# Two-layer decoder with modulated norms, attention, convolution and gated feed-forward

A Trainium2 kernel in raw Bass, and a series of changes to it. Each change is traced through the code, then its result is given.

The kernel streams weight pieces through 388 units while TensorE accumulates token groups in PSUM banks 0 to 3 and uses banks 4 to 7 for transposes, attention and modulation sums. Vector adds up the modulation products as 384 `ada_op` steps, paced by `ADA_PACE`; TensorE reduces each finished job from the fifth on at the units in `ADA_REDUCE`, and the results go to `mod` and `grow`. In norms 0 to 3 TensorE transposes eight turns into PSUM, Scalar and Vector scale them into `hfs`, and each turn is split into a high and a low part in `h`. In the `SHARED` turns Vector scales the first two 128-column blocks and Scalar the last two. Every order between engines, and between dependent ops on Vector, comes from explicit semaphore counts, most of them computed from the tables at the top.

## The inputs

The reference program's inputs, by name, type and shape:

~~~text
x: float32 [1, 256, 2048]
c: float32 [1, 2048]
positions: int32 [1, 256]
ada_w: float32 [2, 2048, 12288]
ada_b: float32 [2, 12288]
norm_mix: float32 [2, 2048]
norm_ffn: float32 [2, 2048]
ab_w_in: float32 [1, 2048, 5632]
sgu_w: float32 [1, 4, 128, 128]
sgu_b: float32 [1, 4, 128]
ab_w_out: float32 [1, 2048, 2048]
conv_w_in: float32 [1, 2048, 6144]
conv_w: float32 [1, 3, 2048]
conv_w_out: float32 [1, 2048, 2048]
ffn_w_gate: float32 [2, 2048, 5632]
ffn_w_up: float32 [2, 2048, 5632]
ffn_w_down: float32 [2, 5632, 2048]
final_norm: float32 [2048]
~~~

## The kernel

This version passes the check below. Parts that the changes do not touch are left out, as marked.

~~~python
from contextlib import ExitStack
import numpy as np
import concourse.bass as bass
from concourse import mybir
F32 = mybir.dt.float32
F32R = mybir.dt.float32r
I32 = mybir.dt.int32
ALU = mybir.AluOpType
ACT = mybir.ActivationFunctionType
AX_X = mybir.AxisListType.X
P = 128
D = 2048
S = 256
KT = D // P
HEADS = 12
GROUPS = 4
D_FF = 5632
COLS = 512
SCALE = float(P) ** -0.5
EPS = 1e-6
ROPE_DIM = 32
HALF = ROPE_DIM // 2
ROPE_THETA = 500000.0
MASKED = -1e30
BRANCHES = ((128, 1), (512, 4), (2048, 16))
HALF_PI = float(np.pi / 2)
SIN_MAX = 3.1415925
TWO_PI_A = 6.28125
TWO_PI_B = round((2 * np.pi - TWO_PI_A) * 2**19) / 2**19
TWO_PI_C = 2 * np.pi - TWO_PI_A - TWO_PI_B
ROUND = 12582912.0
RAW = 8
HIGH = 6
ADA_SLOTS = 6
ADA_COLS = 1024
SH_M, SC_M, G_M, SH_F, SC_F, G_F = range(6)
U_IN, U_OUT, U_F0, U_CI, U_CO, U_F1, U_END = 0, 44, 60, 192, 240, 256, 388
PIECES = 2 * U_END
Q, K, V, SG_U, SG_V = (0, 1, 2), (3, 4, 5), (6, 7, 8), 9, 10
IN_ORDER = (0, 3, 6, 1, 4, 7, 2, 5, 8, 10, 9)
EARLY = 8
VISITS = ([(c, (0,)) for c in IN_ORDER]
          + [(c, (k,)) for k in (1, 2, 3) for c in IN_ORDER[:EARLY]]
          + [(c, (1, 2, 3)) for c in IN_ORDER[EARLY:]])
IN_UNITS = [(v, c, k) for v, (c, ks) in enumerate(VISITS) for k in ks]
LAST = {c: v for v, (c, ks) in enumerate(VISITS)}
UNIT_OF = {v: max(u for u, x in enumerate(IN_UNITS) if x[0] == v) for v in range(len(VISITS))}
VISIT_AT = {u: v for v, u in UNIT_OF.items()}
BEFORE = {v: w for v, (c, ks) in enumerate(VISITS) for w in range(v) if VISITS[w][0] == c}
SEEDED = [v for v in BEFORE if len(VISITS[v][1]) == 1]
KEPT = {c: n for n, c in enumerate((0, 3, 1, 4, 2, 5, 9, 10))}
FIRST_OF = {k: min(u for u, x in enumerate(IN_UNITS) if x[2] == k) for k in range(4)}
G_OUT = len(VISITS)
CHUNKS = 11
HALVES = (range(0, 6), range(6, 11))
FEED_UNITS = 12 * CHUNKS
F_VISITED = 4
F_UNITS = [(k, c, w) for k in range(4) for c in range(F_VISITED) for w in range(2)]
GROUP_UNITS = ([len(ks) for c, ks in VISITS] + 4 * [4] + len(F_UNITS) * [1] + (12 - 2 * F_VISITED) * [4] + 4 * [6]
# ... lines 60 to 62 left out
G_CI = G_F0 + 30 + 6 * F_VISITED
G_CO, G_F1 = G_CI + 12, G_CI + 16
GROUP_END = [sum(GROUP_UNITS[:g + 1]) - 1 for g in range(len(GROUP_UNITS))]
OUT_UNITS = ([(n, k) for k in (0, 1, 3, 2) for n in range(2)]
             + [(n, k) for n in range(2, 4) for k in range(4)])
OUT_LAST = {n: u for u, (n, k) in enumerate(OUT_UNITS)}
GROUP_END[G_OUT:G_OUT + 4] = [U_OUT + OUT_LAST[n] for n in range(4)]
GROUP_END[G_CI], GROUP_END[G_F1] = U_CI + 6, U_F1 + 6
CLOSING = {2 * u + 1: g for g, u in enumerate(GROUP_END)}
USED_TO = [0]
for _v in range(PIECES):
    USED_TO.append(USED_TO[-1] + (_v not in CLOSING))
def visited(f, c):
    return f == 0 and c < F_VISITED
# ... lines 77 to 90 left out
ADA = ([(0, SH_M, q) for q in range(4)] + [(0, G_M, n) for n in range(2)]
       + [(0, SH_F, q) for q in range(4)] + [(0, G_F, n) for n in range(2)]
       + [(1, w, n) for w in (SC_M, SH_M, SC_F, G_M, SH_F, G_F) for n in range(2)])
QUARTERS = 4
QUARTER_OF = {j: (k, q) for k, w in ((0, SH_M), (1, SH_F)) for q in range(4) for j in (ADA.index((0, w, q)),)}
GATES = ((0, G_M), (0, G_F), (1, G_M), (1, G_F))
OPS = [(j, k) for j in range(len(ADA)) for k in range(KT)]
ANGLES_AT, TRIG_AT = 3, 5
REDUCE_AT = {9: 1, 17: 2, 25: 3}
def is_row(j):
    return ADA[j][1] in (G_M, G_F)
def halves(j):
    return 1 if j in QUARTER_OF else 2
def cols_done(layer, which, n):
    j = ADA.index((layer, which, n))
    return COLS_BEFORE[j, halves(j) - 1] + 1
def rows_done(layer, which, n):
    return ROWS_BEFORE[ADA.index((layer, which, n)), 1] + 1
def norm_mod(k, layer, which, q):
    return cols_done(layer, which, q // 2 if k > 1 else q)
def norm_gain(k, q):
    return 8 + 2 * (k - 2) + q // 2 + 1 if k > 1 else 4 * k + q + 1
ADA_PACE = ((-1, KT), (8, 32), (16, 48), (24, 64), (33, 80), (42, 93), (50, 108), (U_F0 - 1, 124), (U_F0 + 19, 160), (U_F0 + 42, 192), (U_CI - 3, 284), (U_CI + 3, 286), (U_F1 - 3, 362), (U_F1 + 3, 364), (U_F1 + 24, 384), (U_END, 384))
def ada_to(u):
    for (u0, a0), (u1, a1) in zip(ADA_PACE, ADA_PACE[1:]):
        if u <= u1:
            return a0 + (a1 - a0) * (max(u, u0) - u0) // (u1 - u0)
SCORE_UNIT = (32, 33, 34, 35, 36, 37, 39, 40, 41, 42, 43, 44)
U_SG = 45
SCORE_AT = {u: n for n, u in enumerate(SCORE_UNIT)}
QK_TURNS = ((30, 0, 0, 0), (31, 0, 1, 0), (32, 0, 0, 1), (33, 0, 1, 1), (34, 1, 0, 0), (35, 1, 1, 0),
            (36, 1, 0, 1), (37, 1, 1, 1), (38, 2, 0, 0), (39, 2, 1, 0), (40, 2, 0, 1), (41, 2, 1, 1))
QK_TURNS = tuple(sorted(QK_TURNS))
QK_AT = {u: [b for b, q in enumerate(QK_TURNS) if q[0] == u] for u in range(U_SG + 2)}
QK_INDEX = {q[1:]: b for b, q in enumerate(QK_TURNS)}
BOUNDARY = [u + d for u in (U_F0, U_CI, U_F1) for d in (-2, -1, 0, 1)]
ADA_REDUCE = {}
for j in range(QUARTERS, len(ADA)):
    u = next(u for u in range(U_END) if ada_to(u) > OPS.index((j, KT - 1))) + 2
    free = [v for v in range(u, U_END) if v - 4 not in SCORE_UNIT and v not in BOUNDARY and not (is_row(j) and v - 4 in BOUNDARY)]
    ADA_REDUCE[j] = tuple(free[:halves(j)])
F_TURNS = {max(ADA_REDUCE[j][0], U_F0 + q + 1): q for j, (k, q) in QUARTER_OF.items() if k and q}
ADA_AT = {u: [(j, n) for j, at in ADA_REDUCE.items() for n, v in enumerate(at) if v == u] for u in range(U_END)}
REDUCED = [(q, 0) for q in range(QUARTERS)] + [r for u in range(U_END) for r in ADA_AT[u]]
RED_INDEX = {r: n for n, r in enumerate(REDUCED)}
ROWS_BEFORE = {r: sum(is_row(j) for j, n in REDUCED[:i]) for i, r in enumerate(REDUCED)}
COLS_BEFORE = {r: i - ROWS_BEFORE[r] for i, r in enumerate(REDUCED)}
RES = ([(G_OUT + n, n, t, n == 3) for n in range(4) for t in range(2)]
# ... lines 139 to 142 left out
       + [(gate_group(1, 10) + 2 + n, n, t, n == 3) for n in range(4) for t in range(2)])
RES_GATE = ((0, G_M), (0, G_F), (0, G_F), (1, G_M), (1, G_F), (1, G_F))
R_OUT, R_F0, R_CO, R_F1 = 0, 8, 24, 32
BY_VE = [sum(r[3] for r in RES[:i]) for i in range(len(RES) + 1)]
BY_POOL = [i - BY_VE[i] for i in range(len(RES) + 1)]
NORM_RES = (None, R_OUT, R_F0 + 8, R_CO, R_F1 + 8)
NORM_OF = {r: k for k in range(1, 5) for r in range(NORM_RES[k], NORM_RES[k] + 8)}
SHARED = [(k, i) for k in (1, 2, 3) for i in (0, 1)]
BY_SA = {}
for _k in range(4):
    for _i in range(8):
        BY_SA[_k, _i] = max(BY_SA.values(), default=0) + (2 if (_k, _i) in SHARED else 4)
def turn_bank(k, i, m):
    if k == 0:
        return 4 + i % 3
    if i < 2:
        return ((4, 4, 5, 5), (6, 6, 4, 4))[i][m]
    return (5, 6, 4)[(i - 2) % 3]
def turned_before(k, i):
    if k == 0:
        return i - 3 if i >= 3 else None
    return (None, None, 0, 1, 1, 2, 3, 4)[i]
TURNS = 5 * [[(t, q) for q in range(4) for t in range(2)]]
def reduced_by(u):
    done = [is_row(j) for v in range(u + 1) for j, n in ADA_AT[v]]
    return sum(done), len(done) - sum(done)
def heads_by(u):
    return sum(v + 4 <= u for v in SCORE_UNIT)
def acc_bank(g, t):
    return 2 * (g % 2) + t
def mod_column(layer, which, n):
    return 6 * KT * layer + KT * which + n
def decoder_kernel(nc, x_in, c_col, pos, ada_w, ada_b, g_mix, g_ffn, w_in, sgu_w, sgu_b, w_out,
                   conv_in, conv_w, conv_out, ff_gate, ff_up, ff_down, g_fin, freq_in, ident_in,
                   mask_in, out):
    with ExitStack() as ctx:
        def sb(name, shape, dt=F32):
            return ctx.enter_context(nc.sbuf_tensor(name, shape, dt))
        def sems(names):
            return [ctx.enter_context(nc.semaphore(n)) for n in names.split()]
        ARENA = 68
        sb("arena", [P, ARENA * 256])
        base = nc.sbuf_base - ARENA * 1024
        def at(name, kb, shape, dt=F32):
            return nc.alloc_sbuf_tensor_at(name, [P, *shape], dt, offset=base + kb * 1024)
        xns = [at("xn0", 52, [3, COLS])] + 4 * [at("xn", 0, [3, COLS])]
        hfs = [at("hf0", 58, [3, COLS])] + 4 * [at("hf", 6, [3, COLS])]
        kept = at("kept", 0, [len(KEPT), 2, COLS])
        mixed = at("mixed", 0, [KT, 2 * S], F32R)
        vtok = at("vtok", 32, [2, HEADS * P])
# ... lines 193 to 246 left out
        ps = ctx.enter_context(nc.psum_tensor("ps", [P, 8, COLS], F32))
        Q_BANK, S_BANK, P_BANK, O_BANK, ADA_BANK = 4, 5, 6, 7, 7
# ... lines 249 to 274 left out
        N_CONST = 10
# ... lines 276 to 280 left out
        def summed(engine, a):
            j, k = OPS[a]
            engine.wait_ge(ada_step, KT * j + k + 1)
        def scaled(engine, k, i, blocks=4):
            if (k, i) in SHARED:
                engine.wait_ge(hf_ve, 2 * SHARED.index((k, i)) + 2)
                if blocks == 4:
                    engine.wait_ge(hf_ready, BY_SA[k, i])
            else:
                engine.wait_ge(hf_ready, BY_SA[k, i] - 4 + blocks)
        def hf_of(k, i, m0, m1):
            return hfs[k][:, i % 3, P * m0:P * m1].rearrange("p (m t) -> p m t", m=m1 - m0)
        def h_of(k, i, m0, m1, low):
            t, q = TURNS[k][i]
            return h[:, 4 * q + m0:4 * q + m1, S * low + P * t:S * low + P * t + P]
        def columns_of(v, j):
            layer, which, n = ADA[j]
            return v[:, :].rearrange("p (w f) -> p w f", f=KT)[:, which:which + 2, 4 * n:4 * n + 4]
        def half_columns(v, j, n):
            layer, which, q = ADA[j]
            col = mod_column(layer, which, 8 * q + 4 * n)
            return v[:, col:col + 4]
        def row_columns(j, n):
            first = ADA_COLS * ADA[j][2] + COLS * n
            return slice(first, first + COLS)
        def kept_of(c, t):
            return kept[:, KEPT[c], t, :] if c in KEPT else vtok[:, t, COLS * (c - 6):COLS * (c - 5)]
        def fkept_of(c, w):
            return fkept[:, 2 * (2 - c) + w] if c < 3 else fkept3[:, w]
        def whole(engine, c):
            for t in range(2):
                freed(engine, LAST[c], t)
        def freed(engine, g, t):
            engine.wait_ge(acc_free[acc_bank(g, t)], g // 2 + 1)
        def rows(w):
            return w.rearrange("(t p) n -> p t n", p=P)
        def layer_rows(w):
            return w.rearrange("l (t p) n -> l p t n", p=P)
        ada_v, gate_v, up_v, down_v = (layer_rows(w) for w in (ada_w, ff_gate, ff_up, ff_down))
        w_in_v, w_out_v, conv_in_v, conv_out_v = (rows(w) for w in (w_in, w_out, conv_in, conv_out))
        def piece_of(v, k, n):
            return v[:, 2 * k:2 * k + 2, COLS * n:COLS * n + COLS]
        def in_turn(groups, turns):
            if turns:
                return [(g, k) for k in range(4) for g in groups]
            return [(g, k) for g in groups for k in range(4)]
# ... lines 327 to 419 left out
            def residual(r):
                g, n, t, on_ve = RES[r]
                freed(pool, g, t)
                xs = x[:, t, COLS * n:COLS * n + COLS]
                nc.gpsimd.tensor_tensor(xs, xs, tmp[:, r % 2, :], ALU.add).then_inc(x_pool, 1)
# ... lines 425 to 442 left out
        def _(sa):
# ... lines 444 to 468 left out
            def evict(dst, g, t, func=ACT.Copy):
                sa.wait_ge(acc_done[t], g + 1)
                nc.scalar.activation(dst, ps[:, acc_bank(g, t), :], func).then_inc(acc_free[acc_bank(g, t)], 1)
# ... lines 472 to 491 left out
            def norm_xn(k, i):
                t, q = TURNS[k][i]
                sa.wait_ge(rstd_ready, 2 * k + t + 1)
                if i >= 3:
                    sa.wait_ge(turned, 8 * k + i - 2)
                nc.scalar.activation(xns[k][:, i % 3, :], x[:, t, COLS * q:COLS * q + COLS], ACT.Identity,
                                     scale=rstd[:, t:t + 1]).then_inc(xn_ready, 1)
            def norm_scaled(k, i, layer, sh, blocks=range(4)):
                t, q = TURNS[k][i]
                sa.wait_ge(turned, 8 * k + i + 1)
                sa.wait_ge(gsc_ready, norm_gain(k, q))
                sa.wait_ge(mod_done, norm_mod(k, layer, sh, q))
                if 8 * k + i >= 3:
                    sa.wait_ge(h_ready, 8 * k + i - 2)
                for m in blocks:
                    f = 4 * q + m
                    col = mod_column(layer, sh, f)
                    nc.scalar.activation(hfs[k][:, i % 3, P * m:P * m + P], ps[:, turn_bank(k, i, m), P * m:P * m + P], ACT.Identity,
                                         bias=mod[:, col:col + 1], scale=gsc[:, f:f + 1]).then_inc(hf_ready, 1)
            def norm_hi(k, i):
                scaled(sa, k, i)
                nc.scalar.activation(h_of(k, i, 0, 4, 0), hf_of(k, i, 0, 4), ACT.Copy).then_inc(h_hi, 1)
            def norm_front(k, i, layer, sh):
                norm_scaled(k, i, layer, sh, range(2))
                scaled(sa, k, i, 2)
                nc.scalar.activation(h_of(k, i, 0, 2, 0), hf_of(k, i, 0, 2), ACT.Copy).then_inc(front_hi, 1)
                norm_back(k, i, layer, sh)
            def norm_back(k, i, layer, sh):
                norm_scaled(k, i, layer, sh, range(2, 4))
                if k:
                    sa.wait_ge(hf_ready, BY_SA[k, i])
                else:
                    scaled(sa, k, i)
                nc.scalar.activation(h_of(k, i, 2, 4, 0), hf_of(k, i, 2, 4), ACT.Copy).then_inc(h_hi, 1)
            def head_hi(n):
                m = SCORE_AT.get(n - 4)
                if m is not None:
                    sa.wait_ge(o_done, m + 1)
                    nc.scalar.activation(mixed[:, m, 0:S], ps[:, O_BANK, 0:S], ACT.Copy).then_inc(o_hi, 1)
            def norm_quarter(q):
                for i in (2 * q, 2 * q + 1):
                    if q:
                        norm_scaled(0, i, 0, SH_M)
                        norm_hi(0, i)
                    else:
# ... lines 537 to 540 left out
            def keep_visit(v, t):
                if v not in BEFORE or v in SEEDED:
                    evict(kept_of(VISITS[v][0], t), v, t)
                if v + 2 < G_OUT and v + 2 in SEEDED:
                    seed(kept_of(VISITS[v + 2][0], t), v + 2, t, BEFORE[v + 2])
            def norm(k, layer, sh, u):
                nc.scalar.activation(warm[:, k - 1:k], eps[:, 1:2], ACT.Sqrt)
                hi_next(u - 2, 0)
                hi_next(u - 2, 1)
                square(NORM_RES[k] + 6)
                norm_std(k, 0)
                norm_xn(k, 0)
                hi_next(u - 1, 0)
                norm_back(k, 0, layer, sh)
                hi_next(u - 1, 1)
                square(NORM_RES[k] + 7)
                norm_std(k, 1)
                norm_xn(k, 1)
                norm_xn(k, 2)
                norm_back(k, 1, layer, sh)
                norm_xn(k, 3)
                hi_next(u, 0)
                hi_next(u, 1)
                norm_later(k, layer, sh, 1)
                hi_next(u + 1, 0)
                hi_next(u + 1, 1)
                norm_later(k, layer, sh, 2)
            def norm_later(k, layer, sh, q):
                for i in (2 * q, 2 * q + 1):
                    if i + 2 < 8:
                        norm_xn(k, i + 2)
                    norm_scaled(k, i, layer, sh)
            def norm_first(u):
# ... lines 574 to 587 left out
                for i in range(3, 5):
                    norm_xn(1, i)
            def feed(f, u0):
                u = u0
                for half in HALVES:
                    nd, nu = len(half), 8 * len(half)
                    silu_at, prod_at, turn_at = chunk_frames(f, half)
                    for n in range(nu + 4 * nd):
                        if u0 + (2 if f else 0) <= u + n < u0 + FEED_UNITS - 2:
                            hi_next(u + n, 0)
                            if n in silu_at:
                                c = silu_at[n]
                                for t in range(2):
                                    if c:
                                        freed(sa, gate_group(f, c - 1) + 1, t)
                                    evict(silu[:, t, :], gate_group(f, c), t, ACT.Silu)
                            if f == 0 and u == u0 and n < 8 * F_VISITED:
                                for t in range(2):
                                    if n < 6 * F_VISITED:
                                        k, c, w = F_UNITS[n]
                                        evict(fkept_of(c, w)[:, t, :], G_F0 + n, t)
                                    if 2 * F_VISITED <= n + 2 < 8 * F_VISITED:
                                        k, c, w = F_UNITS[n + 2]
                                        seed(fkept_of(c, w)[:, t, :], G_F0 + n + 2, t, G_F0 + n + 2 - 2 * F_VISITED)
                            hi_next(u + n, 1)
                            if f and u + n == u0 + 3:
                                norm_later(3, 1, SH_F, 3)
                            if u + n in F_TURNS:
                                q = F_TURNS[u + n]
                                for i in (2 * q, 2 * q + 1):
                                    norm_scaled(1, i, 0, SH_F)
                                for i in (2 * q + 3, 2 * q + 4):
                                    if i < 8:
                                        norm_xn(1, i)
                            if n in turn_at:
                                c = turn_at[n]
                                for t in range(2):
                                    sa.wait_ge(act_turned, 2 * (CHUNKS * f + c) + t + 1)
                                    k = 4 * (c - half[0])
                                    nc.scalar.activation(act[:, k:k + 4, P * t:P * t + P],
                                                         ps[:, 4 + t, :].rearrange("p (m t) -> p m t", m=4), ACT.Copy)\
                                        .then_inc(act_hi, 1)
                            keep_row(u + n)
                            if half[0] and n > nu + nd and (n - nu) % nd == 1:
                                r = (R_F0, R_F1)[f] + 8 + 2 * ((n - nu) // nd - 1)
                                square(r)
                                square(r + 1)
                    u += nu + 4 * nd
# ... lines 636 to 768 left out
            for n in range(2):
                sa.wait_ge(gained, 3 + n + 1)
                nc.scalar.activation(final[:, 4 + n, :], final[:, 4 + n, :], ACT.Identity, scale=rstd[:, 1:2]).then_inc(out_act, 1)
        @block.vector
        def _(ve):
# ... lines 774 to 777 left out
            def lo_next(u, half):
                if half:
                    row_low_part(u)
                if 2 * (u + 2) + half < PIECES:
                    lo_piece(2 * (u + 2) + half)
            def ada_op(a):
# ... lines 784 to 798 left out
                else:
                    if k:
                        ve.wait_ge(ada_step, KT * j + k)
                    nc.vector.scalar_tensor_tensor(out=to, in0=src, scalar=c, in1=to, op0=ALU.mult, op1=ALU.add)\
                        .then_inc(ada_step, 1)
            def ada_ops(u):
                for a in range(ada_to(u - 1), ada_to(u)):
                    ada_op(a)
# ... lines 807 to 817 left out
            def keep_turned(j, n):
                ve.wait_ge(red_done, RED_INDEX[j, n] + 1)
                nc.vector.tensor_reduce(csum[:, :], ps[:, ADA_BANK, :].rearrange("p (m q) -> p m q", m=4), AX_X, ALU.add)\
                    .then_inc(cols_summed, 1)
                ve.wait_ge(cols_summed, COLS_BEFORE[j, n] - len(QUARTER_OF) + 1)
                nc.vector.tensor_tensor(half_columns(mod, j, n), csum[:, :], half_columns(adab, j, n), ALU.add)\
                    .then_inc(mod_done, 1)
# ... lines 825 to 845 left out
            def mean(k, t):
                ve.wait_ge(sq_done, 8 * k + 6 + t + 1)
                nc.vector.tensor_reduce(ms[:, t:t + 1], ss[:, t, :], AX_X, ALU.add).then_inc(ms_ready, 1)
            def inverse(k, t):
                ve.wait_ge(std_ready, 2 * k + t + 1)
                nc.vector.reciprocal(rstd[:, t:t + 1], std[:, t:t + 1]).then_inc(rstd_ready, 1)
            def low_part(k, i, m0, m1):
                nc.vector.tensor_tensor(h_of(k, i, m0, m1, 1), hf_of(k, i, m0, m1), h_of(k, i, m0, m1, 0).bitcast(F32),
                                        ALU.subtract).then_inc(front_ready if m1 == 2 else h_ready, 1)
            def norm_lo(k, i):
                if k:
                    scaled(ve, k, i)
                    nc.vector.tensor_copy(h_of(k, i, 0, 4, 0), hf_of(k, i, 0, 4)).then_inc(h_hi, 1)
                ve.wait_ge(h_hi, 8 * k + i + 1)
                low_part(k, i, 0, 4)
            def norm_scaled(k, i, layer, sh, blocks):
                t, q = TURNS[k][i]
                ve.wait_ge(turned, 8 * k + i + 1)
                ve.wait_ge(gsc_ready, norm_gain(k, q))
                ve.wait_ge(mod_done, norm_mod(k, layer, sh, q))
                for m in blocks:
                    f = 4 * q + m
                    col = mod_column(layer, sh, f)
                    nc.vector.tensor_scalar(hfs[k][:, i % 3, P * m:P * m + P],
                                            ps[:, turn_bank(k, i, m), P * m:P * m + P],
                                            gsc[:, f:f + 1], mod[:, col:col + 1], ALU.mult, ALU.add).then_inc(hf_ve, 1)
            def norm_front(k, i, layer, sh):
                if k:
                    norm_scaled(k, i, layer, sh, range(2))
                    scaled(ve, k, i, 2)
                    nc.vector.tensor_copy(h_of(k, i, 0, 2, 0), hf_of(k, i, 0, 2)).then_inc(front_hi, 1)
                ve.wait_ge(front_hi, 2 * k + i + 1)
                low_part(k, i, 0, 2)
                ve.wait_ge(h_hi, 8 * k + i + 1)
                low_part(k, i, 2, 4)
            def norm(k, layer, sh, of, u):
                scale_gain(layer, sh + 1, 0, of)
                scale_gain(layer, sh + 1, 1, of)
                lo_next(u - 2, 0)
                residual(NORM_RES[k] + 6)
                mean(k, 0)
                inverse(k, 0)
                lo_next(u - 2, 1)
                norm_front(k, 0, layer, sh)
                residual(NORM_RES[k] + 7)
                lo_next(u - 1, 0)
                mean(k, 1)
                inverse(k, 1)
                lo_next(u - 1, 1)
                norm_front(k, 1, layer, sh)
                lo_next(u, 0)
                lo_next(u, 1)
                norm_lo(k, 2)
                norm_lo(k, 3)
                lo_next(u + 1, 0)
                lo_next(u + 1, 1)
                norm_later(k, 2)
                for d in (-2, -1, 0, 1):
                    ada_ops(u + d)
            def norm_later(k, q):
                norm_lo(k, 2 * q)
                norm_lo(k, 2 * q + 1)
            def residual(r):
                g, n, t, on_ve = RES[r]
                layer, which = RES_GATE[r // 8]
                ve.wait_ge(acc_done[t], g + 1)
                ve.wait_ge(row_done, rows_done(layer, which, n // 2))
                if r >= 2 and RES[r - 2][3]:
                    ve.wait_ge(x_ve, BY_VE[r - 1])
                elif r >= 2:
                    ve.wait_ge(x_pool, BY_POOL[r - 1])
                nc.vector.tensor_tensor(tmp[:, r % 2, :], ps[:, acc_bank(g, t), :], grow[:, COLS * n:COLS * n + COLS],
                                        ALU.mult).then_inc(acc_free[acc_bank(g, t)], 1)
                if on_ve:
                    freed(ve, g, t)
                    ve.wait_ge(x_pool, BY_POOL[r])
                    xs = x[:, t, COLS * n:COLS * n + COLS]
                    nc.vector.tensor_tensor(xs, xs, tmp[:, r % 2, :], ALU.add).then_inc(x_ve, 1)
            def norm_first(u):
                lo_next(u - 2, 0)
                residual(NORM_RES[1] + 6)
                mean(1, 0)
                inverse(1, 0)
                lo_next(u - 2, 1)
                norm_front(1, 0, 0, SH_F)
                residual(NORM_RES[1] + 7)
                lo_next(u - 1, 0)
                mean(1, 1)
                inverse(1, 1)
                lo_next(u - 1, 1)
                norm_front(1, 1, 0, SH_F)
            def feed(f, u0):
                u = u0
                for half in HALVES:
                    nd, nu = len(half), 8 * len(half)
                    silu_at, prod_at, turn_at = chunk_frames(f, half)
                    for n in range(nu + 4 * nd):
                        if u0 + (2 if f else 0) <= u + n < u0 + FEED_UNITS - 2:
                            lo_next(u + n, 0)
                            if n in prod_at:
                                c = prod_at[n]
                                g = gate_group(f, c) + 1
                                for t in range(2):
                                    e = 2 * (CHUNKS * f + c) + t
                                    freed(ve, g - 1, t)
                                    if e >= 2:
                                        ve.wait_ge(act_turned, e - 1)
                                    ve.wait_ge(acc_done[t], g + 1)
                                    nc.vector.tensor_tensor(prod[:, t, :], ps[:, acc_bank(g, t), :], silu[:, t, :],
                                                            ALU.mult).then_inc(acc_free[acc_bank(g, t)], 1)
                            if n >= nu and (n - nu) % nd == nd - 1:
                                r = (R_F0, R_F1)[f] + (8 if half[0] else 0) + 2 * ((n - nu) // nd)
                                residual(r)
                                residual(r + 1)
                            lo_next(u + n, 1)
                            if f and u + n == u0 + 4:
                                norm_later(3, 3)
                            if f == 0 and u + n == u0:
                                ada_ops(u0 - 2)
                                ada_ops(u0 - 1)
                            if n in turn_at:
                                c = turn_at[n]
                                for t in range(2):
                                    k = 4 * (c - half[0])
                                    ve.wait_ge(act_hi, 2 * (CHUNKS * f + c) + t + 1)
                                    nc.vector.tensor_tensor(act[:, k:k + 4, S + P * t:S + P * t + P],
                                                            ps[:, 4 + t, :].rearrange("p (m t) -> p m t", m=4),
                                                            act[:, k:k + 4, P * t:P * t + P].bitcast(F32), ALU.subtract)\
                                        .then_inc(act_ready, 1)
                            keep_mod(u + n)
                            ada_ops(u + n)
                            if u + n in F_TURNS:
                                norm_lo(1, 2 * F_TURNS[u + n])
                                norm_lo(1, 2 * F_TURNS[u + n] + 1)
                    u += nu + 4 * nd
            def head_lo(n):
                m = SCORE_AT.get(n - 4)
                if m is not None:
                    ve.wait_ge(o_hi, m + 1)
                    nc.vector.tensor_tensor(mixed[:, m, S:2 * S], ps[:, O_BANK, 0:S], mixed[:, m, 0:S].bitcast(F32),
                                            ALU.subtract).then_inc(o_ready, 1)
            def add_visit(v):
                for t in range(2):
# ... lines 989 to 991 left out
                    nc.vector.tensor_tensor(of, ps[:, acc_bank(v, t), :], of, ALU.add).then_inc(acc_free[acc_bank(v, t)], 1)
            def angle(n, ins):
                ins.then_inc(ang_step, 1)
                ve.wait_ge(ang_step, n)
            def angles():
# ... lines 997 to 1170 left out
        def _(pe):
            def half_unit(u, g, t, first, last, of, k0, half):
# ... lines 1173 to 1185 left out
                if last and half == 1:
                    ins.then_inc(acc_done[t], 1)
                elif t == 1:
                    ins.then_inc(piece_used, 1)
            def begin(g, t):
                if g in SEEDED:
# ... lines 1192 to 1205 left out
            def tokens_unit(u, g, t, n, nu, of, k0=None, between=None, front=None):
                if n == 0:
                    begin(g, t)
                for half in range(2):
                    if front is not None:
                        pe.wait_ge((front_ready, h_ready)[half], (2 * front + t, 8 * front + t)[half] + 1)
                    half_unit(u, g, t, n == 0, n == nu - 1, of, 4 * n if k0 is None else k0, half)
                    if half == 0 and between is not None:
                        norm_turn(*between)
# ... lines 1215 to 1225 left out
            def reduce_cols(j):
                pe.wait_ge(ones_ready, 1)
                sums = ready_sums(j, 0)
                for n in range(8):
                    ins = nc.tensor.matmul(ps[:, ADA_BANK, COLS - 8 + n:COLS - 7 + n], sums[:, P * n:P * n + P],
                                           ones_r[:, 0:1].bitcast(F32), start=True, stop=True)
                ins.then_inc(red_done, 1)
            def turn_cols(j, n):
                sums = ready_sums(j, n)
                for m in range(4):
                    col = COLS * n + P * m
                    ins = turn(ps[:, ADA_BANK, P * m:P * m + P], sums[:, col:col + P])
                ins.then_inc(red_done, 1)
            def reduce_row(j, n):
                ready_sums(j, n)
# ... lines 1241 to 1243 left out
                nc.tensor.matmul(ps[:, ADA_BANK, :], ones_r[:, :], acc_low[:, j % 2, COLS * n:COLS * n + COLS],
                                 start=False, stop=True).then_inc(red_done, 1)
            def idle_work(n):
                pe.wait_ge(ones_ready, 1)
                for _ in range(n):
                    nc.tensor.matmul(ps[:, acc_bank(1, 1), :].rearrange("p (m q) -> p m q", m=4), ones_r[:, :],
                                     ones_r[:, :].unsqueeze(1).to_broadcast([P, 4, P]), start=True, stop=True)
            def reduce_ada(u):
                for j, n in ADA_AT[u]:
                    if heads_by(u):
                        pe.wait_ge(o_ready, min(HEADS, heads_by(u)))
                    if is_row(j):
                        reduce_row(j, n)
                    elif j in QUARTER_OF:
                        reduce_cols(j)
                    else:
                        turn_cols(j, n)
            def turn(to, src):
                return nc.tensor.transpose(to, src, ident[:, :])
            def norm_turn(k, i):
                pe.wait_ge(xn_ready, 8 * k + i + 1)
                if turned_before(k, i) is not None:
                    scaled(pe, k, turned_before(k, i))
                for m in range(4):
                    ins = turn(ps[:, turn_bank(k, i, m), P * m:P * m + P], xns[k][:, i % 3, P * m:P * m + P])
                ins.then_inc(turned, 1)
            def norm_units(k, u, g):
                tokens_unit(u, g, 0, 0, 4, h, front=k)
                tokens_unit(u + 1, g + 1, 0, 0, 4, h, None, (k, 1))
                tokens_unit(u, g, 1, 0, 4, h, None, (k, 2), k)
                tokens_unit(u + 1, g + 1, 1, 0, 4, h, None, (k, 3))
                for n in range(2, 8):
                    q = n // 2
                    if n in (2, 4):
                        norm_turn(k, n + 2)
                        norm_turn(k, n + 3)
                    unit(u + n, g + n % 2, q, 4, h, None if n % 2 else h_ready, lambda t: 8 * k + 2 * q + t + 1)
                    reduce_ada(u + n)
            def feed(f, u0):
                u = u0
                for half in HALVES:
                    nd, nu = len(half), 8 * len(half)
                    silu_at, prod_at, turn_at = chunk_frames(f, half)
                    for n in range(nu + 4 * nd):
                        if f == 0 and u == u0 and n < 8 * F_VISITED:
                            k, c, w = F_UNITS[n]
                            if n == 0:
                                tokens_unit(u0, G_F0, 0, 0, 1, h, front=1)
                                tokens_unit(u0 + 1, G_F0 + 1, 0, 0, 1, h, None, (1, 1))
                                tokens_unit(u0, G_F0, 1, 0, 1, h, front=1)
                                tokens_unit(u0 + 1, G_F0 + 1, 1, 0, 1, h)
                            elif n > 1:
                                unit(u0 + n, G_F0 + n, 0, 1, h, h_ready, lambda t: 8 + 2 * k + t + 1, 4 * k)
                        elif u + n >= u0 + 8:
                            if n < nu:
                                unit(u + n, gate_group(f, half[n // 8]) + n % 8 // 4, n % 4, 4, h)
                            else:
                                m = n - nu
                                g = gate_group(f, half[-1]) + 2 + m // nd
                                if half[0] and n >= nu + 4 * nd - 2:
                                    if n == nu + 4 * nd - 2:
                                        last_units(u + n, g, nd, act, None if f else 2)
                                elif m < nd:
                                    unit(u + n, g, m, nd, act, act_ready,
                                         lambda t: 2 * (CHUNKS * f + half[m]) + t + 1)
                                else:
                                    unit(u + n, g, m % nd, nd, act)
                        if f == 0 or u + n >= u0 + 8:
                            if u + n in F_TURNS:
                                norm_turn(1, 2 * F_TURNS[u + n])
                                norm_turn(1, 2 * F_TURNS[u + n] + 1)
                            if n in turn_at:
                                c = turn_at[n]
                                for t in range(2):
                                    e = 2 * (CHUNKS * f + c) + t
                                    freed(pe, gate_group(f, c) + 1, t)
                                    if e >= 2:
                                        pe.wait_ge(act_ready, e - 1)
                                    for m in range(4):
                                        ins = turn(ps[:, 4 + t, P * m:P * m + P], prod[:, t, P * m:P * m + P])
                                    ins.then_inc(act_turned, 1)
                            reduce_ada(u + n)
                    u += nu + 4 * nd
# ... lines 1327 to 1334 left out
            def heads_out(n):
                m = SCORE_AT.get(n - 4)
                if m is not None:
                    pe.wait_ge(pt_copied, m + 1)
                    if m:
# ... lines 1340 to 1348 left out
                                     start=False, stop=True).then_inc(o_done, 1)
            pe.wait_ge(pool_const, 2)
            pe.wait_ge(const_loaded, 16 * N_CONST)
            for k in range(7, 11):
                summed(pe, OPS.index((0, k)))
                idle_work(3)
            norm_turn(0, 0)
            for k in range(12, 15):
                summed(pe, OPS.index((0, k)))
                idle_work(3)
            reduce_cols(0)
            norm_turn(0, 1)
            idle_work(2)
            for n in range(U_SG + 2):
                if n < 44:
                    v, c, k = IN_UNITS[n]
                    ks = VISITS[v][1]
                    unit(n, v, ks.index(k), len(ks), h, (h_ready if k else front_ready) if n == FIRST_OF[k] else None,
                         lambda t: 2 * k + t + 1, 4 * k)
                else:
                    out_unit(n - 44)
                if n in REDUCE_AT:
                    norm_turn(0, 2 * REDUCE_AT[n])
                    norm_turn(0, 2 * REDUCE_AT[n] + 1)
                    reduce_cols(REDUCE_AT[n])
                for b in QK_AT[n]:
# ... lines 1375 to 1380 left out
                    for m in range(2):
                        for t in range(2):
                            col = P * (2 * p + m)
                            ins = turn(ps[:, Q_BANK, S * m + P * t:S * m + P * t + P], kept[:, KEPT[(Q, K)[kind][i]], t, col:col + P])
                    ins.then_inc(qk_turned, 1)
                m = SCORE_AT.get(n)
                if m is not None:
                    i, j = m // 4, m % 4
                    pe.wait_ge(qk_copied, QK_INDEX[i, 1, j // 2] + 1)
# ... lines 1390 to 1395 left out
                if m is not None:
# ... lines 1397 to 1399 left out
                    for q in range(3):
                        ins = turn(ps[:, P_BANK, P * q:P * q + P], prob[:, m % 2, P * q:P * q + P])
                    ins.then_inc(pt_done, 1)
                heads_out(n)
                if n == U_SG:
                    pe.wait_ge(tril_ready, 1)
                    pe.wait_ge(sc_used, HEADS)
                    pe.wait_ge(qk_copied, len(QK_TURNS))
                    pe.wait_ge(gelu_ready, 1)
                    for t in range(2):
                        for g in range(GROUPS):
                            cols = slice(P * g, P * g + P)
                            ins = nc.tensor.matmul(ps[:, S_BANK - t, cols], wst[:, g, :], kept[:, KEPT[SG_V], t, cols],
                                                   start=True, stop=True)
                        ins.then_inc(mix_done, 1)
                if n == U_SG + 1:
                    pe.wait_ge(gated_ready, 2 * GROUPS)
                    for p in range(2):
                        for m in range(2):
                            for t in range(2):
                                col = P * (2 * p + m)
                                ins = turn(ps[:, S_BANK - p, S * m + P * t:S * m + P * t + P], gated[:, t, col:col + P])
                        ins.then_inc(sg_turned, 1)
                reduce_ada(n)
            for n in range(U_SG + 2 - U_OUT, 14):
# ... lines 1425 to 1430 left out
            for n in range(8, 50):
# ... lines 1432 to 1437 left out
                if i < 4 and step in (9, 10):
# ... lines 1439 to 1445 left out
                    for m in range(2):
                        for t in range(2):
                            col = P * (2 * p + m)
                            ins = turn(ps[:, 4 + p, S * m + P * t:S * m + P * t + P], yt[:, t, col:col + P])
                    ins.then_inc(y_turned, 1)
                if i and step == 1:
                    freed(pe, G_CI + 3 * i - 1, 0)
                    freed(pe, G_CI + 3 * i - 1, 1)
                    for p in range(2):
# ... lines 1455 to 1459 left out
                        for m in range(2):
                            for t in range(2):
                                col = P * (2 * p + m)
                                ins = turn(ps[:, 6 - 2 * p, S * m + P * t:S * m + P * t + P], gb[:, t, col:col + P])
                        ins.then_inc(gb_turned, 1)
                reduce_ada(u)
            for n in range(2, 14):
# ... lines 1467 to 1479 left out
def rope_constant():
    freq = (np.float32(ROPE_THETA) ** (-np.arange(0, ROPE_DIM, 2, dtype=np.float32) / np.float32(ROPE_DIM)))
    return np.broadcast_to(freq.astype(np.float32), (P, HALF))
def kernel(**inputs):
# ... lines 1484 to 1486 left out
    def columns(v):
        return np.moveaxis(v.reshape(*v.shape[:-1], -1, P), -1, 0)
# ... lines 1489 to 1513 left out
    aps = {k: nc.dram_tensor(k, v.shape, mybir.dt.from_np(v.dtype), kind="ExternalInput").ap()
           for k, v in arrays.items()}
    out = nc.dram_tensor("out", (S, D), F32, kind="ExternalOutput").ap()
# ... lines 1517 to 1520 left out
~~~

## The check

Each version is built for the chip and then run in the instruction-level simulator with its race detector on. The run must end, and the outputs must be finite and agree with the reference within bounds. A version can fail by a data race (a PSUM bank conflict among them), a semaphore race, a deadlock, NaN or inf, wrong values, a read of memory that it has not written, or a refusal by the build. The simulator fills memory that was never written with NaN and refuses most reads of bytes that still belong to an earlier tile.

## Change 1, to the kernel above

~~~diff
--- before.py
+++ after.py
@@ -110,7 +110,7 @@
     return cols_done(layer, which, q // 2 if k > 1 else q)
 def norm_gain(k, q):
     return 8 + 2 * (k - 2) + q // 2 + 1 if k > 1 else 4 * k + q + 1
-ADA_PACE = ((-1, KT), (8, 32), (16, 48), (24, 64), (33, 80), (42, 93), (50, 108), (U_F0 - 1, 124), (U_F0 + 19, 160), (U_F0 + 42, 192), (U_CI - 3, 284), (U_CI + 3, 286), (U_F1 - 3, 362), (U_F1 + 3, 364), (U_F1 + 24, 384), (U_END, 384))
+ADA_PACE = ((-1, KT), (8, 32), (16, 48), (24, 64), (33, 80), (42, 93), (50, 108), (U_F0 - 1, 124), (U_F0 + 19, 160), (U_F0 + 42, 192), (U_F1 + 14, 384), (U_END, 384))
 def ada_to(u):
     for (u0, a0), (u1, a1) in zip(ADA_PACE, ADA_PACE[1:]):
         if u <= u1:
@@ -1358,7 +1358,7 @@
                 idle_work(3)
             reduce_cols(0)
             norm_turn(0, 1)
-            idle_work(2)
+            idle_work(9)
             for n in range(U_SG + 2):
                 if n < 44:
                     v, c, k = IN_UNITS[n]
~~~

The change replaces the tail of `ADA_PACE` with one straight ramp from `U_F0 + 42` to `U_F1 + 14` and raises an `idle_work` count from 2 to 9. Two things are to be checked: whether the recomputed `ADA_REDUCE` fills `mod` and `grow` before their readers need them, and whether `ada_ops` deferred at the boundaries never wait on work queued behind them.

From unit 102 to 270 the ramp adds 8 ops per 7 units, so a 16-op job takes 14 units and is reduced two units after its last op. Jobs 12 to 15 (`SC_M`, `SH_M`) reduce at 118 to 161, and norm 2 begins at 190. Jobs 16, 17, 20 and 21 (`SC_F`, `SH_F`) end at 245, and norm 3 begins at 254. Jobs 18 and 19 (`G_M`) end at 217, before `U_CO` = 240. Job 22 (`G_F`) is moved by `v - 4 in BOUNDARY` from 258 to 262; job 23 ends at 273. The first `R_F1` residual comes at `n` = 53, unit 309. `mod` and `grow` are filled in time. `residual` reads the same columns of `grow` for every gate; the last ops of jobs 18 and 22 stand behind the residuals of norms 2 and 3 on Vector's queue, the last readers of the gate before.

`norm` defers ops 291 to 295 and 364 to 368 behind `norm_later(k, 2)`. With `k` above 0, op `a` waits for `a` increments of `ada_step`, all from ops ahead on Vector's queue. Op 368, the first of job 23, follows job 21 in `j % 2`, whose `red_done` count `keep_turned` has already awaited on that queue. Norm 2 needs ops below 256 and norm 3 below 352, the last issued at unit 242, and no reduction lies in `BOUNDARY`. Nothing ahead of the deferred ops waits for them. `idle_work` writes bank 3 and increments nothing.

Verdict: it passes the check.

Result: the version passed the check.

## Change 2, to the kernel above

~~~diff
--- before.py
+++ after.py
@@ -110,7 +110,7 @@
     return cols_done(layer, which, q // 2 if k > 1 else q)
 def norm_gain(k, q):
     return 8 + 2 * (k - 2) + q // 2 + 1 if k > 1 else 4 * k + q + 1
-ADA_PACE = ((-1, KT), (8, 32), (16, 48), (24, 64), (33, 80), (42, 93), (50, 108), (U_F0 - 1, 124), (U_F0 + 19, 160), (U_F0 + 42, 192), (U_CI - 3, 284), (U_CI + 3, 286), (U_F1 - 3, 362), (U_F1 + 3, 364), (U_F1 + 24, 384), (U_END, 384))
+ADA_PACE = ((-1, KT), (8, 32), (16, 48), (24, 64), (33, 80), (42, 93), (50, 108), (U_F0 - 1, 124), (U_F0 + 19, 160), (U_F0 + 42, 192), (U_F1 + 14, 384), (U_END, 384))
 def ada_to(u):
     for (u0, a0), (u1, a1) in zip(ADA_PACE, ADA_PACE[1:]):
         if u <= u1:
~~~

The change replaces the tail of `ADA_PACE`, which nearly paused around `U_CI` and `U_F1`, with one straight ramp ending at `U_F1 + 14`. Two things are to be checked: whether no `ada_op` at those boundaries overwrites sums that `reduce_ada` has yet to read, and whether every `mod_done` and `row_done` count awaited by norms and residuals is reachable in program order.

The ramp adds 8 ops per 7 units, which puts ops 291 to 295 in units 190 to 193 and ops 364 to 368 in units 254 to 257. The first five are `k` 3 to 7 of job 18, and 364 to 367 are `k` 12 to 15 of job 22; they extend sums reduced at 202 and 262. Only op 368 begins a job, 23. The job of equal `j % 2` before it is 21, (1, `SH_F`, 1), reduced at 244 and 245. `norm` issues op 368 behind `norm_later(k, 2)`: `norm_lo(3, 4)` waits for `hf_ready`, Scalar's `norm_scaled` there for `mod_done` 24, and `keep_turned` raises that only behind its `red_done` wait. Job 21 has been read.

Norm 2 awaits `mod_done` up to 16, from the reduction at 161, before unit 190. Norm 3 awaits 22 and 24, from 231 and 245, before 254. `R_CO` residuals await `row_done` 10 and 12, from 203 and 217, before `U_CO` = 240. `R_F1` residuals await 14 and 16, from 263 and 273, and begin at unit 309. Every count is reached by work ahead of its reader.

Verdict: it passes the check.

Result: the version passed the check.

## Change 3, to the kernel above

~~~diff
--- before.py
+++ after.py
@@ -934,6 +934,8 @@
                 inverse(1, 1)
                 lo_next(u - 1, 1)
                 norm_front(1, 1, 0, SH_F)
+                ada_ops(u - 2)
+                ada_ops(u - 1)
             def feed(f, u0):
                 u = u0
                 for half in HALVES:
@@ -958,11 +960,8 @@
                                 residual(r)
                                 residual(r + 1)
                             lo_next(u + n, 1)
-                            if f and u + n == u0 + 4:
-                                norm_later(3, 3)
-                            if f == 0 and u + n == u0:
-                                ada_ops(u0 - 2)
-                                ada_ops(u0 - 1)
+                            if f and u + n in (u0 + 2, u0 + 4):
+                                norm_later(3, (u + n - u0) // 2 + 1)
                             if n in turn_at:
                                 c = turn_at[n]
                                 for t in range(2):
@@ -1358,7 +1357,7 @@
                 idle_work(3)
             reduce_cols(0)
             norm_turn(0, 1)
-            idle_work(2)
+            idle_work(9)
             for n in range(U_SG + 2):
                 if n < 44:
                     v, c, k = IN_UNITS[n]
~~~

On Vector, the change moves two `ada_ops` calls from `feed` to the end of `norm_first`, adds a `norm_later(3, 2)` call in `feed`, and on TensorE lengthens an `idle_work` call. Two things are to be checked: whether the moved `ada_ops` wait on nothing that needs later Vector work, and whether each `norm_lo(3, i)` runs exactly once, as `h_hi` and `h_ready` counts assume.

With `u` at `U_F0`, `ada_ops(u - 2)` and `ada_ops(u - 1)` are ops 120 to 123, `k` 8 to 11 of job 7. Their wait, `ve.wait_ge(ada_step, KT * j + k)`, counts earlier ops, all ahead on Vector's queue, and the `norm_front` before them needs only job 6. The move holds.

`norm` still calls `norm_later(k, 2)`, and `feed` with `f` = 1 now calls `norm_later(3, 2)` again at `u0 + 2`, so `norm_lo(3, 4)` is issued twice. The first time `h_hi` stands at 28, and the wait for 8 · 3 + 4 + 1 = 29 holds the subtraction until its `tensor_copy` is done. By the second time turns 4 and 5 have raised `h_hi` to 30. The copy writes `h_of(k, i, 0, 4, 0)`, the wait for 29 passes at once, and `low_part` reads those bytes. The Trainium skill's page "VectorE: DVE Perf Modes" states that the DRAIN does not make a same-engine read after write safe, and reports stale reads measured with no semaphore between two consecutive DVE ops.

The repeat also over-counts `h_ready`, but that subtraction posts the first surplus count, so the unordered read of `h` comes first.

Verdict: it fails with a data race.

Result: the version failed with a data race.

~~~text
RaceCondition: Single-core race (core 0)
READ(h) without proper synchronization with prior op WRITE(h) which is DVE instruction #1283, but this READ is only synchronized with DVE instructions through #1278.
Prior Instruction I-9555 : DVE TensorCopy wait:S[hf_ready]>=104 out=[dt.float32r@h_set+4096:[[8192, 128], [512, 4], [1, 128]]] in=[dt.float32@hf_52_set+512:[[1536, 128], [1, 512]]]  update:S[h_hi]++1
Current Instruction I-9557 : DVE TensorTensor wait:S[h_hi]>=29 out=[dt.float32r@h_set+4352:[[8192, 128], [512, 4], [1, 128]]] in=[dt.float32@hf_52_set+512:[[1536, 128], [1, 512]], dt.float32@h_set+4096:[[8192, 128], [512, 4], [1, 128]]] op=AluOpType.subtract  update:S[h_ready]++1
~~~

## Change 4, on top of change 1

~~~diff
--- before.py
+++ after.py
@@ -110,7 +110,7 @@
     return cols_done(layer, which, q // 2 if k > 1 else q)
 def norm_gain(k, q):
     return 8 + 2 * (k - 2) + q // 2 + 1 if k > 1 else 4 * k + q + 1
-ADA_PACE = ((-1, KT), (8, 32), (16, 48), (24, 64), (33, 80), (42, 93), (50, 108), (U_F0 - 1, 124), (U_F0 + 19, 160), (U_F0 + 42, 192), (U_F1 + 14, 384), (U_END, 384))
+ADA_PACE = ((-1, KT), (8, 32), (16, 48), (24, 64), (33, 80), (42, 93), (50, 108), (U_F0 - 1, 124), (U_F0 + 19, 160), (U_F0 + 42, 192), (U_CI - 3, 284), (U_CI + 3, 286), (U_F1 - 3, 362), (U_F1 + 3, 364), (U_F1 + 24, 384), (U_END, 384))
 def ada_to(u):
     for (u0, a0), (u1, a1) in zip(ADA_PACE, ADA_PACE[1:]):
         if u <= u1:
~~~

The change puts back the longer `ADA_PACE` table, with its near-flat stretches around `U_CI` and `U_F1`, and leaves `idle_work(9)` in place. Two things are to be checked: whether the recomputed `ADA_REDUCE` units follow the `ada_ops` they sum and precede the readers of `mod` and `grow`, and whether `idle_work` writes only a bank holding no live data.

`ADA_REDUCE` takes the first unit at which a job's last op is issued, adds 2, and picks the first free units from there. With the table put back, jobs 12 to 15 reduce at units 120 to 166, and norm 2, their reader, begins at 190. Job 17 has its last op at 197 and reduces at 199 and 200; job 21 has its last op at 246 and reduces at 248 and 249. Norm 3 begins at 254. `G_M` jobs 18 and 19 end at 224, before `U_CO` = 240. `G_F` jobs 22 and 23 end at 267 and 283, and the first `R_F1` residual comes at unit 309. Each reduction lies between its ops and its readers.

`idle_work` writes `ps[:, acc_bank(1, 1), :]`, bank 2 · 1 + 1 = 3, and increments nothing. The two transposes before the call use banks 4 and 5, and `reduce_cols` uses bank 7. Group 1 is the first group in bank 3; it is not in `SEEDED`, and its matmuls follow on the same TensorE queue, where the Trainium skill's page "TensorE: Matmul & The Clock Gate" states that matmuls complete in program order. `evict` reads it only after `acc_done[1]` reaches 2.

Verdict: it passes the check.

Result: the version passed the check.
